# A change to a kernel

A Trainium2 kernel in raw Bass. Each change is traced through the code before it is run; then its result is given, and at the end why.

## The inputs

From the reference program:

~~~python
D_MODEL = 2048
BATCH = 1
SEQ = 256
DEPTH = 1
CHUNK = 64
PLE_DIM = 256
EPS = 1e-6
ATT_HEAD_DIM = 64
ATT_WIDTH = D_MODEL // 2
ATT_HEADS = ATT_WIDTH // ATT_HEAD_DIM
BAND_CHUNKS = 9
MAX_REL_DIST = 256
GLA_HEADS = 4
GLA_WIDTH = D_MODEL // 2
GLA_DV = GLA_WIDTH // GLA_HEADS
GLA_KEY_WIDTH = GLA_WIDTH // 2
GLA_DK = GLA_KEY_WIDTH // GLA_HEADS
GLA_GATE_RANK = 16
GLA_GATE_TAU = 16.0
MIX_WIDTH = ATT_WIDTH + GLA_WIDTH
IN_SPLITS = (ATT_WIDTH, ATT_WIDTH, ATT_WIDTH,
             GLA_KEY_WIDTH, GLA_KEY_WIDTH,
             GLA_WIDTH, GLA_WIDTH,
             GLA_GATE_RANK)
IN_PROJ_WIDTH = sum(IN_SPLITS)
D_FF = 5632
CONV_WIDTH = 3
HEAD_DIM = 64
A_Q_HEADS = 16
A_KV_HEADS = 4
A_GROUP = A_Q_HEADS // A_KV_HEADS
WINDOW = 128
B_HEADS = 16
BLOCK = 128
D_FF_2 = ((8 * D_MODEL // 3 + 255) // 256) * 256
A_Q_W = A_Q_HEADS * HEAD_DIM
A_KV_W = A_KV_HEADS * HEAD_DIM
B_W = B_HEADS * HEAD_DIM
IN_WIDTH = sum(IN_SPLITS_2)
_drawn_inputs = setup_inputs
def setup_inputs(seed=0):
    out = dict(first_inputs(seed))
    for name, value in second_inputs(seed + 1).items():
        if name != "x":
            out[name + "_2"] = value
    return out
def setup_inputs(seed=0):
    import zlib
    import numpy as np
    out = dict(_drawn_inputs(seed))
    spreads = {}
    factors = {'b_ffn_conv': 3.537,
     'norm_ple_w': 6.219,
     'norm_mix_g_2': 5.25,
     'sink_logits_2': 34.841,
     'norm_ffn_g_2': 4.071,
     'norm_final_g_2': 7.633}
    for name, (base, spread) in spreads.items():
        noise = np.random.default_rng([zlib.crc32(name.encode()), seed]).standard_normal(out[name].shape)
        drawn = base * np.exp(spread * noise) if base else spread * noise
        out[name] = __import__('jax').numpy.asarray(drawn.astype(out[name].dtype))
    for name, factor in factors.items():
        out[name] = (out[name] * factor).astype(out[name].dtype)
    return out
~~~

## The kernel

This version passes the check below. Parts that the changes do not touch are left out, as marked.

~~~python
from contextlib import ExitStack
import concourse.bass as bass
from concourse import mybir
F32 = mybir.dt.float32
F32R = mybir.dt.float32r
ACT = mybir.ActivationFunctionType
ALU = mybir.AluOpType
AXX = mybir.AxisListType.X
P = 128
T = 256
TB = T // P
D = 2048
KT = D // P
NT = 512
EPS = 1e-6
RING = 4
CHUNK_KT = 2
HD = 64
HEADS = 16
PAIRS = HEADS // 2
MAX_REL = 256
ATT_W = HEADS * HD
GLA_HEADS = 4
GLA_DK = 128
GLA_DV = 256
GLA_KW = GLA_HEADS * GLA_DK
GLA_W = GLA_HEADS * GLA_DV
RANK = 16
TAU = 16.0
LOOK = 64
QA1, KA1, VA1 = 0, ATT_W, 2 * ATT_W
QG1 = 3 * ATT_W
# ... lines 33 to 36 left out
FF = 5632
FKT = FF // P
# ... lines 39 to 42 left out
QB2, KB2, VB2 = 1536, 2560, 3584
GATES2 = 4608
C_IN1 = 0
C_OUT1 = C_IN1 + GATE1 // NT * 8
C_UP1 = C_OUT1 + D // NT * 8
C_DOWN1 = C_UP1 + 2 * FF // NT * 8
# ... lines 49 to 67 left out
G_X1 = 0
# ... lines 69 to 76 left out
N_IN1, N_F1, N_PLE, N_END1, N_IN2, N_F2, N_END2 = range(7)
# ... lines 78 to 80 left out
R_TILES = (10, 11)
GATE_SLOT, UP_SLOT, LOG_SLOT, DECAY_SLOT, GTURN_SLOT = 12, 15, 18, 24, 28
# ... lines 83 to 85 left out
W_TILE, S_TILE, IN2_TILES = 3, 9, 17
WINDOW_SLOTS = tuple(range(6, 38, 4))
STICK_TURN = 40
STICK_SLOTS = tuple(range(2, 34, 4))
TURN_IN, SECOND, WEIGHTS, WEIGH = -2, 1, 4, 6
def pair_at(starts, s):
    return starts.index(s) if s in starts else None
def banks(p):
    return 2 * (p % 2), 2 * (p % 2) + 1
# ... lines 95 to 102 left out
SCORES_FREE = 3 * P
SINK_FREE = SCORES_FREE + 4
NEG = -1e30
MASKED = -3e38
def pair(v, p):
    return v[p] if isinstance(v, tuple) else v
def two_blocks_kernel(nc, x, p, norm_mix_w, w_in, rel_bias, w_gate_up, b_gate, gla_norm_w, w_out, norm_ffn_w,
# ... lines 110 to 112 left out
    with ctx:
        def sem(name):
            return ctx.enter_context(nc.semaphore(name))
        place = [nc.sbuf_base + (-nc.sbuf_base) % 64]
        def sb(name, shape, dt=F32, at=None):
            size = 4
            for n in shape[1:]:
                size *= n
            size += -size % 64
            if at is None:
                at = place[0]
                place[0] += size
            else:
                ends.append(at + size)
            return nc.alloc_sbuf_tensor_at(name, shape, dt, offset=at)
# ... lines 128 to 136 left out
        A = sb("A", [P, KT, 2, T], F32R)
        AH, AL = A[:, :, 0, :], A[:, :, 1, :]
        WR = sb("WR", [P, RING, CHUNK_KT, NT])
        WH = sb("WH", [P, RING, CHUNK_KT, NT], F32R)
        WL = sb("WL", [P, RING, CHUNK_KT, NT], F32R)
        junk = sb("junk", [P, NT])
# ... lines 143 to 150 stand in the diff
        base = place[0] + (-place[0]) % 512
        assert stationary % 2048 == 0 and base % 512 == 0
        P1 = sb("P1", [P, TB, R_TILES[0] * NT], at=base)
        o1 = base + TB * R_TILES[0] * NT * 4
        late_a = base + QK_TILES[0] * NT * 4 + NT * 4
        late_b = late_a + R_TILES[0] * NT * 4
        LG = sb("LG", [P, TB, GLA_KW], at=late_a)
# ... lines 158 to 173 stand in the diff
        KI = sb("KI", [P, GLA_HEADS, T], at=o2 + 12288)
        ST = sb("ST", [P, 3, GLA_HEADS, GLA_DV], at=o2 + 16384)
        WGS = sb("WGS", [P, KT * 2 * RANK + P - 2 * RANK], F32R, at=o2 + 28672)
        wg_halves = WGS[:, 0:KT * 2 * RANK].rearrange("p (k h n) -> p k h n", h=2, n=RANK)
# ... lines 178 to 195 left out
        BL = sb("BL", [P, FKT, T], F32R, at=base + FKT * T * 4)
# ... lines 197 to 199 left out
        DG = sb("DG", [P, TB, P], at=o3 + 8192)
# ... lines 201 to 212 left out
        PQ = sb("PQ", [P, TB, GATES2], at=base)
# ... lines 214 to 225 left out
        rmax2 = sb("rmax2", [P, HEADS, 2], at=late_gates + 6656)
        sk = sb("sk", [P, HEADS], at=o4 + 32768)
        dist = sb("dist", [P, 2 * P], at=o4 + 32960)
        QK3 = sb("QK3", [P, PAIRS, 2, T], at=stationary + 16384)
# ... lines 230 to 236 stand in the diff
        ML = sb("ML", [P, KT, T], F32R, at=base + 16384)
        assert max(ends) <= nc.sbuf_usable_end, (max(ends), nc.sbuf_usable_end)
        acc = ctx.enter_context(nc.psum_tensor("acc", [P, 2, TB, NT], F32))
        tp = ctx.enter_context(nc.psum_tensor("tp", [P, 4, NT], F32))
        def acc_bank(n):
            return acc[:, n // 2, n % 2, :]
        w_loaded = [sem(f"w_loaded{s}") for s in range(RING)]
        hi_done, lo_done, chunk_used = sem("hi_done"), sem("lo_done"), sem("chunk_used")
        acc_free = [sem("acc_free0"), sem("acc_free1")]
        turned, turned_hi, turned_lo = sem("turned"), sem("turned_hi"), sem("turned_lo")
        x_in = [sem(f"x_in{n}") for n in range(KT // CHUNK_KT)]
        x_scaled, squared, sums, mean, root, inv_ready = (
            sem("x_scaled"), sem("squared"), sem("sums"), sem("mean"), sem("root"), sem("inv_ready"))
        norm_first, norms_in, convs_in, masks, mask_step = sem("norm_first"), sem("norms_in"), sem("convs_in"), sem("masks"), sem("mask_step")
        bias_in, bias_masked = sem("bias_in"), sem("bias_masked")
        qk_turned, qk_copied, qk_copied_v = sem("qk_turned"), sem("qk_copied"), sem("qk_copied_v")
# ... lines 253 to 257 left out
        gate_in, gate_pad, gate_hi, gate_lo, gate_pe, gate_v = (
            sem("gate_in"), sem("gate_pad"), sem("gate_hi"), sem("gate_lo"), sem("gate_pe"), sem("gate_v"))
        gla_in, logit_full, logit_step, softplus, la_done = (
            sem("gla_in"), sem("logit_full"), sem("logit_step"), sem("softplus"), sem("la_done"))
# ... lines 262 to 265 left out
        at_full, at_zero, at_copied, at_masked = sem("at_full"), sem("at_zero"), sem("at_copied"), sem("at_masked")
# ... lines 267 to 269 left out
        p_in, vec_turned, vec_ready = sem("p_in"), sem("vec_turned"), sem("vec_ready")
        u_low, u_ready, inv_spread, inv_row_full, inv_row_done = (
            sem("u_low"), sem("u_ready"), sem("inv_spread"), sem("inv_row_full"), sem("inv_row_done"))
        c_init, tap1, conv_done, gelu_done, h_ready, h_hi, h_lo = (
            sem("c_init"), sem("tap1"), sem("conv_done"), sem("gelu_done"),
            sem("h_ready"), sem("h_hi"), sem("h_lo"))
        hb_turned, hb_hi, hb_lo, g_mul = sem("hb_turned"), sem("hb_hi"), sem("hb_lo"), sem("g_mul")
        fw_in, sk_in, kd_done, sink_set = sem("fw_in"), sem("sk_in"), sem("kd_done"), sem("sink_set")
        o_full, o_hi, o_lo = sem("o_full"), sem("o_hi"), sem("o_lo")
        z_full, m_done, z_read, ez_done, ln_done, sp_done, arg_full, a_done, stick_pv = (
            sem("z_full"), sem("m_done"), sem("z_read"), sem("ez_done"), sem("ln_done"), sem("sp_done"),
            sem("arg_full"), sem("a_done"), sem("stick_pv"))
        def slices_of(count):
# ... lines 283 to 290 stand in the diff
        def evacuated(n):
            return acc_free[n % 2], A_IN1 + n // 2 + 1
# ... lines 293 to 298 stand in the diff
        def wide(v, shape):
            return v.to_broadcast(shape)
        def rows(w, kt, cols):
            return w[kt * P:(kt + CHUNK_KT) * P, cols].rearrange("(a p) n -> p a n", p=P)
# ... lines 303 to 305 left out
        def _(sp):
# ... lines 307 to 314 left out
            def load_narrow(w, kt, cols, base, j, it, per):
# ... lines 316 to 318 left out
                sp.dma_start(WR[:, n % RING].rearrange("p a (b n) -> p (a b) n", n=T),
                             w[kt * P:(kt + 4) * P, cols].rearrange("(a p) n -> p a n", p=P)
                             ).then_inc(w_loaded[n % RING], 16)
# ... lines 322 to 324 left out
            def plain(w, base, n0, n1):
                with sp.Fori(n0, n1) as n:
                    tile(w, n * NT, KT, base, 0, n, 8)
            sp.dma_start(norm_rows[0:KT, :], by_row(norm_mix_w)).then_inc(norm_first, 16)
            def load_x(n):
# ... lines 330 to 336 stand in the diff
                if n > 1:
                    load_x(n)
                load(w_in, CHUNK_KT * n, slice(QG1, QG1 + NT), C_IN1, n)
            def queries_and_keys(n, i):
                for q in range(KT // CHUNK_KT):
                    j = C_IN1 + 8 * n + q
                    sp.wait_ge(hi_done, j - RING + 1)
                    sp.wait_ge(lo_done, j - RING + 1)
# ... lines 345 to 387 left out
        def _(pool):
# ... lines 389 to 405 left out
            pool.wait_ge(x_in[2], 16)
# ... lines 407 to 412 left out
            pool.wait_ge(mask_step, 7)
            pool.memset(tri_le[0:LOOK, LOOK:P], 0.0).then_inc(masks, 1)
# ... lines 415 to 433 stand in the diff
                pool.tensor_tensor(U[:, n % 2], U[:, n % 2], wide(inv_row[:], [P, 2, T]), ALU.mult).then_inc(u_ready, 1)
            pool.wait_ge(h_lo, 1 + 2 * (FF // NT))
            pool.dma_start(pin[:], p.rearrange("(a p) n -> p a n", p=P)).then_inc(p_in, 16)
            pool.wait_ge(chunk_used, C_PROJ)
# ... lines 438 to 448 left out
            for tb in range(TB):
                for twin in range(2):
                    pool.tensor_copy(KD[:, tb, :, twin, :], PQ[:, tb, KA2:KA2 + KV_HEADS * HD]
                                     .rearrange("p (g d) -> p g d", d=HD)).then_inc(kd_done, 1)
# ... lines 453 to 455 left out
        def _(pe):
            def chunk(H, L, kt, base, j, a, first, last, it=None, per=0, into=acc):
                n = base + j
                if n:
                    pe.wait_ge(lo_done, (n if it is None else n + per * it) + 1)
# ... lines 461 to 466 stand in the diff
                        begin, end = first and k == 0, last and k == CHUNK_KT - 1
                        pe.matmul(o, H[:, kt + k, cols], WH[:, s, k], start=begin, stop=False)
                        pe.matmul(o, H[:, kt + k, cols], WL[:, s, k], start=False, stop=False)
                        mm = pe.matmul(o, L[:, kt + k, cols], WH[:, s, k], start=False, stop=end)
                mm.then_inc(chunk_used, 1)
            def tile(H, L, nk, base, j0, a, count, it=None, per=0, each=1, kt0=0, between=None, groups=None, into=acc):
# ... lines 473 to 479 stand in the diff
                        between(q)
            def turn(src, group, gs, ready=None, every=False):
                for g in gs:
                    n = group + g
                    if every:
                        pe.wait_ge(*ready(g))
                    elif ready is not None and g % 2 == 0:
                        pe.wait_ge(*ready(g // 2))
                    if n >= 4:
                        pe.wait_ge(turned_lo, n - 3)
                    for k in range(2):
                        for tb in range(TB):
                            mm = pe.transpose(tp[:, n % 4, k * T + tb * P:k * T + (tb + 1) * P],
                                              src(2 * g + k, tb), ident[:])
                    mm.then_inc(turned, 1)
            def x_cols(kt, tb):
                return X[:, tb, kt * P:(kt + 1) * P]
# ... lines 497 to 517 left out
            def half(h):
                return slice((h % 2) * HD, (h % 2 + 1) * HD)
            def scores(p, g, Q, K, k_at):
                for a, b, c in ((0, P, P), (P, T, T)):
                    for h in (2 * p, 2 * p + 1):
                        o = tp[:, banks(p)[h % 2], a:a + c]
                        mm = pe.matmul(o, Q[half(h), p, a:b], K[half(h), k_at(h), 0:c], start=True, stop=True)
                        if a:
                            mm.then_inc(s_full, 1)
            def turn_weights(p, g, B, extra=0):
                pe.wait_ge(p_scaled, 2 * g + 2)
                for h in range(2):
                    for b in range(3):
# ... lines 531 to 541 stand in the diff
                for n in range(count):
                    pe.matmul(acc_bank(2)[:, 0:P], neg_ones[:], neg_ones[:], start=True, stop=True)
            pe.wait_ge(ones_set, 1)
            keep_busy(3)
            pe.wait_ge(masks, 1)
            pe.wait_ge(norm_first, 16)
            pe.transpose(acc_bank(3)[:, 0:KT], norm_rows[0:KT, :], ident[0:KT, 0:KT]).then_inc(vec_turned, 1)
            def turn_convs(q):
# ... lines 550 to 556 left out
                for n in range(4):
                    mm = pe.transpose(acc_bank(2)[:, n * 2 * FKT:(n + 1) * 2 * FKT], conv_rows[:, n, :],
                                      ident[0:2 * FKT, 0:2 * FKT])
                mm.then_inc(vec_turned, 1)
            def x_landed(g):
                return x_in[g], 16
            def turn_next(q):
                turn_convs(q)
# ... lines 565 to 571 stand in the diff
                for b in range(4):
                    mm = pe.transpose(tp[:, bank, b * P:(b + 1) * P], block_of(b // TB, b % TB), ident[:])
                mm.then_inc(qk_turned, 1)
            def v_band(h, kb):
# ... lines 576 to 579 left out
            def gate_logits():
                pe.wait_ge(gate_lo, 1)
                for k in range(KT):
                    cols = slice(k * 2 * RANK, k * 2 * RANK + P)
                    mm = pe.matmul(tp[:, 0, :], WGS[:, cols], A[:, k].rearrange("p h t -> p (h t)"), start=(k == 0),
                                   stop=(k == KT - 1))
                mm.then_inc(gate_pe, 1)
            def gla_slot(s):
# ... lines 588 to 597 stand in the diff
                    pe.wait_ge(la_done, 1)
                    for tb in range(TB):
                        mm = pe.matmul(tp[:, tb, :], tri_gt[:], LA[:, tb, :], start=True, stop=True)
                    mm.then_inc(end_full, 1)
                elif s == DECAY_SLOT + 1:
                    for tb in range(TB):
                        for h in range(GLA_HEADS):
                            mm = pe.matmul(tp[:, 2 + h // 2, (h % 2) * T + tb * P:(h % 2) * T + (tb + 1) * P],
                                           LA[:, tb, h * P:(h + 1) * P], tri_le[:], start=True, stop=True)
                    mm.then_inc(cum_full, 1)
                elif GTURN_SLOT <= s < GTURN_SLOT + GLA_HEADS:
# ... lines 609 to 613 left out
                    for m, col in enumerate((QG_COL, KG_COL)):
                        for tb in range(TB):
                            mm = pe.transpose(tp[:, h, m * T + tb * P:m * T + (tb + 1) * P],
                                              P1[:, tb, col + h * P:col + (h + 1) * P], ident[:])
                    mm.then_inc(g_turned, 1)
                elif s in (STATE_SLOT, STATE_SLOT + 1):
# ... lines 620 to 623 left out
                    for h in range(2 * (s - STATE_SLOT), 2 * (s - STATE_SLOT) + 2):
                        for c in range(2):
                            rows_c = slice(c * LOOK, (c + 1) * LOOK)
                            mm = pe.matmul(tp[:, 2 * c + h // 2, (h % 2) * GLA_DV:(h % 2 + 1) * GLA_DV],
# ... lines 628 to 700 left out
            pe.wait_ge(o_lo, PAIRS)
            four_tiles(y1_cols, G_Y1 - 4, ZH, ZL, C_OUT1, A_OUT1, lambda n: (yg_done, n - 1), ahead=True,
                       after=turn_ahead(x_cols, G_F1, slices_of(A_OUT1), 2, 6))
            def narrow_tile(j0, a, count, it=None, between=None):
                pe.wait_ge(acc_free[a], count if it is None else count + 2 * it)
                for q in range(4):
                    n = C_UP1 + j0 + q
# ... lines 708 to 722 stand in the diff
            def both(kt):
                return A[:, kt].rearrange("p h t -> p (h t)")
            def last_groups(q):
                if q == 1:
                    turn(x_cols, G_F1, [6, 7], slices_of(A_OUT1))
                if q < 3:
                    pe.wait_ge(turned_lo, G_F1 + 2 * q + 4)
            def spread_inv(q):
                if q == 2:
                    pe.wait_ge(inv_spread, 1)
                    for tb in range(TB):
                        mm = pe.matmul(tp[:, 0, tb * P:(tb + 1) * P], neg_ones[:], DG[:, tb], start=True, stop=True)
# ... lines 735 to 775 left out
            def window_slot(s):
# ... lines 777 to 790 left out
                if p is not None:
                    pe.wait_ge(pt_copied, HEADS + 2 * p + 2)
                    weigh(p, PT2, v_window)
                q = s - STICK_TURN
                if q >= 0:
                    if q in (0, 2):
                        pe.wait_ge(o_lo, 2 * PAIRS - 1 + q // 2)
                    if q >= 4:
                        pe.wait_ge((qk_copied, qk_copied_v)[q % 2], PAIRS // 2 + 3 + (q - 4) // 2 + 1)
# ... lines 800 to 824 stand in the diff
                    arguments(p)
                p = pair_at(STICK_SLOTS, s)
                if p is not None:
                    pe.wait_ge((qk_copied, qk_copied_v)[p % 2], PAIRS // 2 + 3 + p // 2 + 1)
                    if p >= 2:
                        pe.wait_ge(o_lo, 2 * PAIRS + p - 1)
# ... lines 831 to 842 stand in the diff
            for n in range(S_TILE, IN2_TILES):
                tile(XH, XL, KT, C_IN2, 8 * n, n % 2, A_IN2 + n // 2,
                     between=lambda q: stick_slot(8 * (n - S_TILE) + q))
            pe.wait_ge(o_lo, 3 * PAIRS)
# ... lines 847 to 861 left out
            def turn_h(it, first):
                def go(q):
# ... lines 864 to 868 left out
                    for fb in range(4):
                        for tb in range(TB):
                            mm = pe.transpose(tp[:, fb // 2, (fb % 2) * T + tb * P:(fb % 2) * T + (tb + 1) * P],
# ... lines 872 to 908 left out
        def _(act):
            def hi(base, js, it=None, per=0):
                for j in js:
                    n = base + j
                    if n >= C_END:
                        continue
                    at = n if it is None else n + per * it
                    act.wait_ge(w_loaded[n % RING], 16 * landed(n) if it is None
                                else 16 * landed(n) + 16 * (per // RING) * it)
                    if it is not None or n >= RING:
                        act.wait_ge(chunk_used, at - RING + 1)
                    act.activation(WH[:, n % RING], WR[:, n % RING], ACT.Copy).then_inc(hi_done, 1)
            def turn(H, group, gs, w=None):
                for g in gs:
                    n = group + g
                    act.wait_ge(turned, n + 1)
                    if w is None:
                        last = act.activation(H[:, 2 * g:2 * g + 2, :].rearrange("p a t -> p (a t)"), tp[:, n % 4, :],
                                              ACT.Copy)
                    else:
                        for k in range(2):
                            last = act.activation(H[:, 2 * g + k, :], tp[:, n % 4, k * T:(k + 1) * T], ACT.Copy,
                                                  scale=gain(w, 2 * g + k))
                    last.then_inc(turned_hi, 1)
            def squares(ready, norm, slices=range(4)):
                for n in slices:
                    act.wait_ge(*ready(n))
                    if norm == 0 and n == 0:
                        act.wait_ge(sums_clear, 1)
                    if norm and n == 0:
                        act.wait_ge(sums, norm)
                    for tb in range(TB):
                        k = 8 * norm + 2 * n + tb
                        if k:
                            act.wait_ge(squared, k)
                        act.activation(junk[:], X[:, tb, n * NT:(n + 1) * NT], ACT.Square,
                                       accum_out=ss[:, tb, n:n + 1]).then_inc(squared, 1)
# ... lines 946 to 952 left out
            def start(base, H, group, w, ready, norm, done=0):
                for n in range(4):
                    hi_and_turn(base, 4 + n, H, group, [4 + n], w)
                    if n >= done:
                        squares(ready, norm, [n])
                if done:
                    hi(base, [8])
                sqrt_of(norm)
# ... lines 961 to 982 stand in the diff
                mid = P + extra
                act.wait_ge(s_neg, n + 1)
# ... lines 985 to 990 left out
            def copy_weights(p, g, B):
                for h in range(2):
# ... lines 993 to 995 left out
                    act.activation(B[:, h, :], tp[:, banks(p)[h], 0:3 * P], ACT.Copy).then_inc(pt_copied, 1)
            def out_hi(H, kt, p, g):
                act.wait_ge(o_full, g + 1)
                act.activation(H[:, kt, :], tp[:, banks(p)[0], 0:T], ACT.Copy).then_inc(o_hi, 1)
            def copy_pair(Q, K, m, p, bank):
                if m % 2 == 0:
                    act.wait_ge(qk_turned, m + 1)
# ... lines 1003 to 1016 stand in the diff
                    act.wait_ge(logit_step, 4)
                    act.activation(LG[:], LG[:], ACT.Exp).then_inc(softplus, 1)
                elif s == LOG_SLOT + 1:
# ... lines 1020 to 1214 left out
            def gates(n):
                a = (S_TILE + n) % 2
                act.wait_ge(chunk_used, C_IN2 + 8 * (S_TILE + n + 1))
                if n == 4:
                    act.wait_ge(o_full, 2 * PAIRS)
                for tb in range(TB):
# ... lines 1221 to 1228 stand in the diff
                if p is not None:
                    for h in (2 * p, 2 * p + 1):
                        act.wait_ge(arg_full, h + 1)
                        act.wait_ge(o_full, 2 * PAIRS + p)
                        act.activation(SA[:, h % 2, :], tp[:, banks(p)[h % 2], 0:3 * P], ACT.Exp).then_inc(a_done, 1)
                for late in range(2):
                    p = pair_at(STICK_SLOTS, s - late)
                    if p is not None:
                        h = 2 * p + late
                        act.wait_ge(z_read, h + 1)
# ... lines 1239 to 1249 stand in the diff
            hi(C_BR, range(28, 32))
            hi_and_turn(C_BR, 32, MH, G_M2, range(4))
            hi_and_turn(C_OUT2, 4, MH, G_M2, range(4, 8))
            hi(C_OUT2, range(8, 30))
# ... lines 1254 to 1293 left out
        def _(dve):
            def lo(base, js, it=None, per=0):
                for j in js:
                    n = base + j
                    if n >= C_END:
                        continue
                    at = n if it is None else n + per * it
                    dve.wait_ge(hi_done, at + 1)
                    dve.tensor_tensor(WL[:, n % RING], WR[:, n % RING], WH[:, n % RING].bitcast(F32),
                                      ALU.subtract).then_inc(lo_done, 1)
            def turn(H, L, group, gs, w=None):
                for g in gs:
                    n = group + g
                    dve.wait_ge(turned_hi, n + 1)
                    if w is None:
                        last = dve.tensor_tensor(L[:, 2 * g:2 * g + 2, :].rearrange("p a t -> p (a t)"), tp[:, n % 4, :],
                                                 H[:, 2 * g:2 * g + 2, :].bitcast(F32).rearrange("p a t -> p (a t)"),
                                                 ALU.subtract)
                    else:
                        for k in range(2):
                            last = dve.scalar_tensor_tensor(
                                L[:, 2 * g + k, :], tp[:, n % 4, k * T:(k + 1) * T], gain(w, 2 * g + k),
                                H[:, 2 * g + k, :].bitcast(F32), ALU.mult, ALU.subtract)
                    last.then_inc(turned_lo, 1)
# ... lines 1318 to 1347 left out
            dve.memset(neg_ones[:], -1.0).then_inc(ones_set, 1)
            dve.memset(smean[:], 0.0).then_inc(acc_free[0], 1)
            dve.memset(ss[:], 0.0).then_inc(sums_clear, 1)
# ... lines 1351 to 1359 stand in the diff
                turn(AH, AL, G_X1, [n], 0)
                lo(C_IN1, [n])
            lo(C_IN1, [8])
            dve.wait_ge(vec_turned, 2)
            dve.tensor_copy(gnw[:], acc_bank(3)[:, 6 * KT:6 * KT + GLA_DV // P]).then_inc(gnw_in, 1)
            dve.tensor_copy(vec[:, KT:6 * KT], acc_bank(3)[:, KT:6 * KT]).then_inc(vec_ready, 1)
            dve.tensor_copy(vec[:, 6 * KT:], acc_bank(2)[:, 0:8 * FKT]).then_inc(acc_free[1], 1)
            dve.wait_ge(vec_ready, 2)
# ... lines 1368 to 1390 left out
            def state(c, h, bank):
# ... lines 1392 to 1395 left out
                else:
                    dve.scalar_tensor_tensor(ST[:, c, h, :], ST[:, c - 1, h, :], EB[:, h, (c + 1) * LOOK - 1:(c + 1) * LOOK],
                                             upd, ALU.mult, ALU.add).then_inc(state_done, 1)
            def gla_slot(s):
                if s == GATE_SLOT - 2:
                    dve.wait_ge(gate_hi, 1)
                    dve.tensor_tensor(WGL, WG[:], WGH.bitcast(F32), ALU.subtract).then_inc(gate_lo, 1)
                elif s == GATE_SLOT:
                    dve.wait_ge(gate_pe, 1)
# ... lines 1405 to 1412 stand in the diff
                                                 ALU.mult, ALU.add).then_inc(logit_step, 1)
                elif s == UP_SLOT + 1:
# ... lines 1415 to 1548 left out
            def up1(it, split):
                for half in range(2):
# ... lines 1551 to 1564 left out
                    dve.tensor_tensor(BL[:, rows_h, :], CV[:, 0], BH[:, rows_h, :].bitcast(F32),
                                      ALU.subtract).then_inc(h_lo, 1)
                    split([j + 7])
            with dve.Fori(0, FF // NT) as i:
                up1(i, lambda js: lo(C_UP1, js, i, 16))
            def last_down():
                lo(C_DOWN1, range(70, 81))
# ... lines 1572 to 1579 stand in the diff
                    for tb in range(TB):
                        last = dve.tensor_copy(PP[:, tb, n * NT:(n + 1) * NT], acc[:, 0, tb, :])
                    last.then_inc(acc_free[0], 1)
                lo(C_PROJ, [4 + n])
# ... lines 1584 to 1681 left out
            for s in range(8 * (IN2_TILES - S_TILE)):
# ... lines 1683 to 1686 left out
                lo(C_IN2, [8 * S_TILE + 4 + s])
                for late in range(2):
                    p = pair_at(STICK_SLOTS, s - 1 - late)
                    if p is not None:
# ... lines 1691 to 1696 stand in the diff
            lo(C_BR, range(4, 8))
            dve.wait_ge(acc_free[0], A_BR[0])
            dve.wait_ge(acc_free[1], A_BR[1])
            def merge(n, second, first=None):
                ga, gb = PG[:, :, bass.ds(n * NT, NT)], PG[:, :, bass.ds(n * NT + D, NT)]
                dve.wait_ge(chunk_used, 8 * n + (C_BR + 4))
                dve.tensor_tensor(ga, acc[:, 0] if first is None else first, ga, ALU.mult).then_inc(acc_free[0], 1)
# ... lines 1704 to 1795 left out
~~~

## The check

Each version is built for the chip and then run in the instruction-level simulator with its race detector on. The run must end, and the outputs must be finite and agree with the reference within bounds. A version can fail by a data race, a semaphore race, a deadlock, NaN or inf, wrong values, a read of memory that it has not written, or a refusal by the build. The simulator fills memory that was never written with NaN and refuses most reads of bytes that still belong to an earlier tile.

## Change 1, to the kernel above

~~~diff
--- before.py
+++ after.py
@@ -143,8 +143,7 @@
         ident = sb("ident", [P, P])
         neg_tri = sb("neg_tri", [P, P])
         neg_ones = sb("neg_ones", [P, P])
-        ident_r = sb("ident_r", [P, P], F32R)
-        mask_r = sb("mask_r", [P, P], F32R)
+        neg_mask = sb("neg_mask", [P, P])
         smean = sb("smean", [P, TB])
         sroot = sb("sroot", [P, TB])
         inv = sb("inv", [P, 7, TB])
@@ -158,16 +157,17 @@
         LM = sb("LM", [P, TB, GLA_KW], at=late_a + 4096)
         glT = sb("glT", [2 * RANK, T], at=late_a + 8192)
         LA = sb("LA", [P, TB, GLA_KW], at=late_b)
-        wgu = sb("wgu", [2 * RANK, GLA_KW], at=late_b + 4096)
+        wgu = sb("wgu", [3 * 2 * RANK, GLA_KW], at=late_b + 4096)
         bgb = sb("bgb", [P, GLA_KW], at=late_b + 6144)
         tri_le = sb("tri_le", [P, P], at=late_a + 9216)
         tri_gt = sb("tri_gt", [P, P], at=late_a + 9728)
-        neg_mask = sb("neg_mask", [P, P], at=late_b + 9216)
         WG = sb("WG", [P, KT, RANK], at=late_b + 8192)
+        wgu_r = sb("wgu_r", [3 * 2 * RANK, GLA_KW], F32R, at=o1)
         EN = sb("EN", [P, GLA_HEADS, T], at=o1)
         AT = sb("AT", [P, TB * GLA_HEADS, P], at=o1 + 4096)
         BIAS = sb("BIAS", [P, HEADS, 3 * P], at=o1 + 8192)
         o2 = o1 + 32768
+        gl_r = sb("gl_r", [3 * 2 * RANK, T], F32R, at=o2)
         EB = sb("EB", [P, GLA_HEADS, T], at=o2)
         KE = sb("KE", [P, TB, GLA_KW], at=o2 + 4096)
         QD = sb("QD", [P, GLA_HEADS, T], at=o2 + 8192)
@@ -230,7 +230,13 @@
         QT3, KT3 = QK3[:, :, 0, :], QK3[:, :, 1, :]
         SM = sb("SM", [P, 4, SCORES_FREE], at=base)
         SE = sb("SE", [P, 4, SCORES_FREE], at=base + GATES2 * 4)
+        SEL = sb("SEL", [P, 4, SCORES_FREE], F32R, at=base)
         SA = sb("SA", [P, 2, SCORES_FREE], at=base + 6144)
+        SEH = sb("SEH", [P, 4, SCORES_FREE], F32R, at=base + GATES2 * 4 + 6144)
+        ident_r = sb("ident_r", [P, P], F32R, at=base + 9216)
+        mask_r = sb("mask_r", [P, 2, P], F32R, at=base + 9728)
+        ones_r = sb("ones_r", [P, P], F32R, at=base + 10752)
+        tri_r = sb("tri_r", [P, P], F32R, at=base + 11264)
         XH = sb("XH", [P, KT, T], F32R, at=o4)
         XL = sb("XL", [P, KT, T], F32R, at=o4 + 16384)
         MH = sb("MH", [P, KT, T], F32R, at=base)
@@ -283,8 +289,9 @@
             return lambda n: (acc_free[n % 2], pair(count, n % 2) + n // 2 + 1)
         def slices_scaled(first):
             return lambda n: (x_scaled, first + n + 1)
-        masks_r = sem("masks_r")
-        gate_half = sem("gate_half")
+        masks_r, sp_high, sp_split = sem("masks_r"), sem("sp_high"), sem("sp_split")
+        gate_half, gl_hi, up_hi, up_lo = sem("gate_half"), sem("gl_hi"), sem("up_hi"), sem("up_lo")
+        gl_lo = sem("gl_lo")
         m_ready = sem("m_ready")
         weighted, scaled_act, scaled_dve = sem("weighted"), sem("scaled_act"), sem("scaled_dve")
         inv_both, gnw_in = sem("inv_both"), sem("gnw_in")
@@ -293,6 +300,7 @@
         fg_in, out_done, last_added = sem("fg_in"), sem("out_done"), sem("last_added")
         rows_done, late_square, sums_clear = sem("rows_done"), sem("late_square"), sem("sums_clear")
         first_in, first_hi, first_lo, ones_set = sem("first_in"), sem("first_hi"), sem("first_lo"), sem("ones_set")
+        first_turned, first_xhi, first_xlo = sem("first_turned"), sem("first_xhi"), sem("first_xlo")
         block = ctx.enter_context(nc.Block())
         def gain(w, kt):
             return gnw[:, kt % 2:kt % 2 + 1] if w is gnw else nw[:, w, kt:kt + 1]
@@ -330,7 +338,6 @@
                 cols = slice(n * T, (n + 1) * T)
                 sp.dma_start(X[:, :, cols], x[:, cols].rearrange("(a p) n -> p a n", p=P)).then_inc(x_in[n], 16)
             load_x(0)
-            sp.dma_start(WR[:, 0, 0], w_in[0:P, QG1:QG1 + NT]).then_inc(first_in, 16)
             load_x(1)
             sp.dma_start(WR[:, 0, 1], w_in[P:2 * P, QG1:QG1 + NT]).then_inc(w_loaded[0], 16)
             for n in range(1, KT // CHUNK_KT):
@@ -415,19 +422,22 @@
             pool.memset(tri_gt[LOOK:P, 0:LOOK], 0.0).then_inc(masks, 1)
             pool.wait_ge(chunk_used, 3)
             pool.dma_start(WG[:], w_in[:, GATE1:GATE1 + RANK].rearrange("(k p) n -> p k n", p=P)).then_inc(gate_in, 16)
-            for half in range(2):
-                pool.dma_start(wgu[half * RANK:(half + 1) * RANK, :], w_gate_up).then_inc(gla_in, 16)
+            for copy in range(6):
+                pool.dma_start(wgu[copy * RANK:(copy + 1) * RANK, :], w_gate_up).then_inc(gla_in, 16)
             pool.dma_start(bgb[:], b_gate.partition_broadcast(P)).then_inc(gla_in, 16)
-            pool.wait_ge(chunk_used, 20)
-            pool.dma_start(BIAS[:], bass.AP(tensor=rel_bias.tensor, offset=1,
-                                            ap=[[1, P], [2 * MAX_REL + 1, HEADS], [1, 3 * P]])).then_inc(bias_in, 16)
-            pool.wait_ge(bias_in, 16)
-            pool.memset(BIAS[0:LOOK, :, P:P + LOOK], MASKED).then_inc(bias_masked, 1)
-            pool.wait_ge(bias_masked, 1)
             pool.memset(AT[:], 0.0).then_inc(at_zero, 1)
+            for n in range(4):
+                pool.wait_ge(chunk_used, 20 + 5 * n)
+                heads = slice(4 * n, 4 * n + 4)
+                pool.dma_start(BIAS[:, heads, :], bass.AP(tensor=rel_bias.tensor, offset=1 + 4 * n * (2 * MAX_REL + 1),
+                                                          ap=[[1, P], [2 * MAX_REL + 1, 4], [1, 3 * P]])
+                               ).then_inc(bias_in, 16)
+            pool.wait_ge(at_zero, 1)
             pool.wait_ge(at_copied, 1)
             pool.affine_select(out=AT[:], in_=AT[:], compare_op=ALU.is_ge, fill=0.0, base=0,
                                pattern=[[0, TB * GLA_HEADS], [1, P]], channel_multiplier=-1).then_inc(at_masked, 1)
+            pool.wait_ge(bias_in, 64)
+            pool.memset(BIAS[0:LOOK, :, P:P + LOOK], MASKED).then_inc(bias_masked, 1)
             pool.wait_ge(inv_row_done, 1)
             for n in range(4 * (FF // NT)):
                 pool.wait_ge(acc_free[n % 2], A_UP1 + n // 2 + 1)
@@ -461,6 +471,7 @@
                 for k in range(CHUNK_KT):
                     if n == 0:
                         pe.wait_ge(*((first_lo, 1), (lo_done, 1))[k])
+                        pe.wait_ge(*((first_xlo, 1), (turned_lo, 1))[k])
                     for tb in range(TB):
                         cols = slice(tb * P, (tb + 1) * P)
                         o, s = into[:, a, tb, :] if into is acc else into[:, tb, :], n % RING
@@ -473,7 +484,7 @@
                 if into is acc:
                     pe.wait_ge(acc_free[a], count if it is None else count + each * it)
                 for q in range(nk // CHUNK_KT):
-                    if groups is not None:
+                    if groups is not None and base + j0 + q:
                         pe.wait_ge(turned_lo, groups + kt0 // 2 + q + 1)
                     chunk(H, L, kt0 + CHUNK_KT * q, base, j0 + q, a, q == 0, q == nk // CHUNK_KT - 1, it, per, into)
                     if between is not None:
@@ -531,11 +542,11 @@
                         col = b * P + (extra if b else 0)
                         mm = pe.transpose(tp[:, banks(p)[h], b * P:(b + 1) * P], B[:, h, col:col + P], ident[:])
                     mm.then_inc(pt_full, 1)
-            def weigh(p, B, v_of):
+            def weigh(p, B, v_of, at=(0, T)):
                 o = tp[:, banks(p)[0], :]
                 for kb in range(TB):
                     for h in range(2):
-                        mm = pe.matmul(o[half(h), kb * P:T], v_of(2 * p + h, kb), B[:, h, kb * T:kb * T + T - kb * P],
+                        mm = pe.matmul(o[half(h), kb * P:T], v_of(2 * p + h, kb), B[:, h, at[kb]:at[kb] + T - kb * P],
                                        start=(kb == 0), stop=(kb == 1), skip_group_check=True)
                 mm.then_inc(o_full, 1)
             def keep_busy(count):
@@ -565,7 +576,13 @@
                 if q < 6:
                     turn(x_cols, G_X1, [2 + q], x_landed, True)
             keep_busy(2)
-            turn(x_cols, G_X1, range(2), x_landed, True)
+            pe.wait_ge(x_in[0], 16)
+            for k in range(CHUNK_KT):
+                for tb in range(TB):
+                    mm = pe.transpose(tp[:, 0, k * T + tb * P:k * T + (tb + 1) * P], x_cols(k, tb), ident[:])
+                mm.then_inc(turned if k else first_turned, 1)
+            keep_busy(3)
+            turn(x_cols, G_X1, [1], x_landed, True)
             keep_busy(1)
             tile(AH, AL, KT, C_IN1, 0, 0, A_IN1, groups=G_X1, between=turn_next)
             def turn_four(m, block_of, bank):
@@ -588,10 +605,11 @@
                 if s == GATE_SLOT:
                     gate_logits()
                 elif s == UP_SLOT:
-                    pe.wait_ge(gate_v, 1)
-                    pe.wait_ge(gla_in, 48)
+                    pe.wait_ge(gl_lo, 1)
+                    pe.wait_ge(gl_hi, 2)
+                    pe.wait_ge(up_lo, 1)
                     for tb in range(TB):
-                        mm = pe.matmul(tp[:, 2 + tb, :], glT[:, tb * P:(tb + 1) * P], wgu[:], start=True, stop=True)
+                        mm = pe.matmul(tp[:, 2 + tb, :], gl_r[:, tb * P:(tb + 1) * P], wgu_r[:], start=True, stop=True)
                     mm.then_inc(logit_full, 1)
                 elif s == DECAY_SLOT:
                     pe.wait_ge(masks, 5)
@@ -708,15 +726,24 @@
                     pe.wait_ge(lo_done, (n if it is None else n + 16 * it) + 1)
                     high = WH[:, n % RING].rearrange("p a (b n) -> p (a b) n", n=T)
                     low = WL[:, n % RING].rearrange("p a (b n) -> p (a b) n", n=T)
-                    for k in range(4):
-                        kt = 4 * q + k
-                        for f in range(2):
-                            o, cols = acc[:, a, f, :], slice(f * P, (f + 1) * P)
-                            if kt == 0:
-                                pe.matmul(o, high[:, k, cols], both(kt), start=True, stop=False)
-                            pe.matmul(o[:, 0:T], low[:, k, cols], AH[:, kt], start=False, stop=False)
-                            if kt:
-                                mm = pe.matmul(o, high[:, k, cols], both(kt), start=False, stop=(kt == KT - 1))
+                    places = [(k, f) for k in range(4) for f in range(2)]
+                    def remainders():
+                        for k, f in places:
+                            mm = pe.matmul(acc[:, a, f, 0:T], low[:, k, f * P:(f + 1) * P], AH[:, 4 * q + k], start=False,
+                                           stop=False)
+                        return mm
+                    def rounded():
+                        for k, f in places:
+                            kt = 4 * q + k
+                            mm = pe.matmul(acc[:, a, f, :], high[:, k, f * P:(f + 1) * P], both(kt), start=(kt == 0),
+                                           stop=(kt == KT - 1))
+                        return mm
+                    if q % 2 == 0:
+                        rounded()
+                        mm = remainders()
+                    else:
+                        remainders()
+                        mm = rounded()
                     mm.then_inc(chunk_used, 1)
                     if between is not None:
                         between(q)
@@ -800,25 +827,23 @@
                     turn_four(PAIRS + 6 + q,
                               lambda b, tb: PQ[:, tb, (QB2, KB2)[b] + q * P:(QB2, KB2)[b] + (q + 1) * P], q % 4)
             def logits(p):
-                for a, b, c in ((0, P, 0), (P, T, T)):
+                for a, b, c in ((0, P, P), (P, T, 0)):
                     for h in (2 * p, 2 * p + 1):
                         z = tp[:, banks(p)[h % 2], c:c + T - a]
                         pe.matmul(z, KT3[half(h), p, a:b], QT3[half(h), p, a:T], start=(a == 0), stop=False,
                                   skip_group_check=True)
                 for h in range(2):
-                    z = tp[:, banks(p)[h], :]
-                    pe.matmul(z[:, 0:3 * P].rearrange("p (b q) -> p b q", q=P)[:, 0:3:2, :], ident_r[:],
-                              wide(mask_r[:, None, :], [P, 2, P]), start=False, stop=True,
-                              skip_group_check=True).then_inc(z_full, 1)
+                    pe.matmul(tp[:, banks(p)[h], 0:T], ident_r[:], mask_r[:].rearrange("p b q -> p (b q)"), start=False,
+                              stop=True, skip_group_check=True).then_inc(z_full, 1)
             def arguments(p):
                 for h in (2 * p, 2 * p + 1):
-                    pe.wait_ge(sp_done, h + 1)
+                    pe.wait_ge(sp_split, h + 1)
                     z, i = tp[:, banks(p)[h % 2], :], h % 4
-                    pe.matmul(z[:, P:T], neg_ones[:], SE[:, i, T:3 * P], start=False, stop=False, skip_group_check=True)
-                    pe.matmul(z[:, T:3 * P], neg_tri[:], SE[:, i, T:3 * P], start=False, stop=False,
-                              skip_group_check=True)
-                    pe.matmul(z[:, 0:T], neg_tri[:], SE[:, i, 0:T], start=False, stop=True,
-                              skip_group_check=True).then_inc(arg_full, 1)
+                    for S in (SEH, SEL):
+                        pe.matmul(z[:, T:3 * P], ones_r[:], S[:, i, 0:P], start=False, stop=False, skip_group_check=True)
+                        mm = pe.matmul(z[:, 0:3 * P], tri_r[:], S[:, i, :], start=False, stop=(S is SEL),
+                                       skip_group_check=True)
+                    mm.then_inc(arg_full, 1)
             def stick_slot(s):
                 p = pair_at(STICK_SLOTS, s - WEIGHTS)
                 if p is not None:
@@ -831,12 +856,12 @@
                     elif p == 0:
                         pe.wait_ge(qk_copied, PAIRS // 2 + 7)
                         pe.wait_ge(qk_copied_v, PAIRS // 2 + 7)
-                        pe.wait_ge(masks_r, 1)
+                        pe.wait_ge(masks_r, 5)
                     logits(p)
                 p = pair_at(STICK_SLOTS, s - WEIGH)
                 if p is not None:
                     pe.wait_ge(a_done, 2 * p + 2)
-                    weigh(p, SA, lambda h, kb: PQ[:, kb, VB2 + h * HD:VB2 + (h + 1) * HD])
+                    weigh(p, SA, lambda h, kb: PQ[:, kb, VB2 + h * HD:VB2 + (h + 1) * HD], (P, 0))
             for n in range(W_TILE, S_TILE):
                 tile(XH, XL, KT, C_IN2, 8 * n, n % 2, A_IN2 + n // 2,
                      between=lambda q: window_slot(8 * (n - W_TILE) + q))
@@ -961,22 +986,28 @@
             def plain(base, n_it, per=16):
                 with act.Fori(0, n_it) as i:
                     hi(base, range(4, 4 + per), i, per)
+            act.dma_start(WR[:, 0, 0], w_in[0:P, QG1:QG1 + NT]).then_inc(first_in, 16)
             act.preload_act_table_set("sqrt_and_others")
+            act.wait_ge(vec_ready, 1)
+            act.wait_ge(first_turned, 1)
+            act.activation(AH[:, 0, :], tp[:, 0, 0:T], ACT.Copy, scale=gain(0, 0)).then_inc(first_xhi, 1)
             act.wait_ge(first_in, 16)
             act.activation(WH[:, 0, 0], WR[:, 0, 0], ACT.Copy).then_inc(first_hi, 1)
-            act.wait_ge(vec_ready, 1)
-            for n in range(4):
+            act.wait_ge(turned, 1)
+            act.wait_ge(first_xlo, 1)
+            act.activation(AH[:, 1, :], tp[:, 0, T:2 * T], ACT.Copy, scale=gain(0, 1)).then_inc(turned_hi, 1)
+            act.wait_ge(w_loaded[0], 16)
+            act.activation(WH[:, 0, 1], WR[:, 0, 1], ACT.Copy).then_inc(hi_done, 1)
+            def x_squares(n):
+                squares(lambda n: (turned, G_X1 + 2 * n + 2), N_IN1, [n])
+            for n in range(1, 8):
                 turn(AH, G_X1, [n], 0)
-                if n == 0:
-                    act.wait_ge(w_loaded[0], 16)
-                    act.activation(WH[:, 0, 1], WR[:, 0, 1], ACT.Copy).then_inc(hi_done, 1)
-                else:
-                    hi(C_IN1, [n])
-            for n in range(4):
-                turn(AH, G_X1, [4 + n], 0)
-                hi(C_IN1, [4 + n])
-                squares(lambda n: (turned, G_X1 + 2 * n + 2), N_IN1, [n])
-            hi(C_IN1, range(8, 10))
+                hi(C_IN1, [n])
+                if n in (2, 4, 6):
+                    x_squares(n // 2 - 1)
+            hi(C_IN1, [8])
+            x_squares(3)
+            hi(C_IN1, [9])
             sqrt_of(N_IN1)
             hi(C_IN1, range(10, 12))
             def exps(n, h, S, B, M, R, extra=0):
@@ -1003,14 +1034,16 @@
                     act.activation(Q[:, p, :], tp[:, bank, 0:T], ACT.Copy, scale=HD ** -0.5)
                     act.activation(K[:, p, :], tp[:, bank, T:2 * T], ACT.Copy).then_inc(qk_copied, 1)
             def gla_slot(s):
-                if s == GATE_SLOT - 3:
-                    act.wait_ge(masks, 5)
-                    act.activation(ident_r[:], ident[:], ACT.Copy)
-                    act.activation(mask_r[:], neg_mask[:], ACT.Copy).then_inc(masks_r, 1)
-                elif s == GATE_SLOT - 2:
+                if s == GATE_SLOT - 2:
                     act.wait_ge(gate_in, 16)
                     act.wait_ge(gate_pad, 1)
                     act.activation(WGH, WG[:], ACT.Copy).then_inc(gate_hi, 1)
+                elif s == GATE_SLOT:
+                    act.wait_ge(gla_in, 16 * 7)
+                    act.activation(wgu_r[:], wgu[:], ACT.Copy).then_inc(up_hi, 1)
+                    act.wait_ge(gate_v, 1)
+                    for copy in (0, 2):
+                        act.activation(gl_r[copy * 2 * RANK:(copy + 1) * 2 * RANK, :], glT[:], ACT.Copy).then_inc(gl_hi, 1)
                 elif s == LOG_SLOT - 1:
                     act.preload_act_table_set("natural_log_exp_and_others")
                 elif s == LOG_SLOT:
@@ -1221,8 +1254,14 @@
                     last = act.activation(PG[:, tb, n * NT:(n + 1) * NT], acc[:, a, tb, :], ACT.Sigmoid,
                                           scale=inv[:, N_IN2, tb:tb + 1])
                 last.then_inc(acc_free[a], 1)
-                if 8 * n < STICK_SLOTS[-1] + WEIGHTS:
+                if 8 * n + 9 < STICK_SLOTS[-1] + WEIGHTS:
                     act.preload_act_table_set("natural_log_exp_and_others")
+            act.wait_ge(qk_turned, 2 * PAIRS + 6)
+            act.activation(ident_r[:], ident[:], ACT.Copy).then_inc(masks_r, 1)
+            act.activation(ones_r[:], neg_ones[:], ACT.Copy).then_inc(masks_r, 1)
+            act.activation(tri_r[:], neg_tri[:], ACT.Copy).then_inc(masks_r, 1)
+            for n in range(2):
+                act.activation(mask_r[:, n, :], neg_mask[:], ACT.Copy).then_inc(masks_r, 1)
             for s in range(8 * (IN2_TILES - S_TILE)):
                 hi(C_IN2, [8 * S_TILE + 4 + s])
                 p = pair_at(STICK_SLOTS, s - WEIGHTS)
@@ -1239,11 +1278,17 @@
                         act.activation(SE[:, h % 4, :], SE[:, h % 4, :], ACT.Exp).then_inc(ez_done, 1)
                         act.wait_ge(ez_done, h + 1)
                         act.activation(SE[:, h % 4, :], SE[:, h % 4, :], ACT.Ln, bias=1.0).then_inc(ln_done, 1)
+                    p = pair_at(STICK_SLOTS, s - 2 - late)
+                    if p is not None:
+                        h = 2 * p + late
+                        act.wait_ge(sp_done, h + 1)
+                        act.activation(SEH[:, h % 4, :], SE[:, h % 4, :], ACT.Copy).then_inc(sp_high, 1)
                 p = pair_at(STICK_SLOTS, s - WEIGH)
                 if p is not None:
                     out_hi(AH, PAIRS + p, p, 2 * PAIRS + p)
-                if s % 8 == 7:
-                    gates(s // 8)
+                if s % 8 == 1 and s > 8:
+                    gates(s // 8 - 1)
+            gates(IN2_TILES - S_TILE - 1)
             hi(C_BR, range(4, 12))
             with act.Fori(1, D // NT - 1) as i:
                 hi(C_BR, range(4, 12), i, 8)
@@ -1351,9 +1396,14 @@
             dve.memset(WGS[:, KT * 2 * RANK:].bitcast(F32), 0.0).then_inc(gate_pad, 1)
             dve.wait_ge(vec_turned, 1)
             dve.tensor_copy(vec[:, 0:KT], acc_bank(3)[:, 0:KT]).then_inc(vec_ready, 1)
+            dve.wait_ge(first_xhi, 1)
+            dve.scalar_tensor_tensor(AL[:, 0, :], tp[:, 0, 0:T], gain(0, 0), AH[:, 0, :].bitcast(F32), ALU.mult,
+                                     ALU.subtract).then_inc(first_xlo, 1)
             dve.wait_ge(first_hi, 1)
             dve.tensor_tensor(WL[:, 0, 0], WR[:, 0, 0], WH[:, 0, 0].bitcast(F32), ALU.subtract).then_inc(first_lo, 1)
-            turn(AH, AL, G_X1, [0], 0)
+            dve.wait_ge(turned_hi, 1)
+            dve.scalar_tensor_tensor(AL[:, 1, :], tp[:, 0, T:2 * T], gain(0, 1), AH[:, 1, :].bitcast(F32), ALU.mult,
+                                     ALU.subtract).then_inc(turned_lo, 1)
             dve.wait_ge(hi_done, 1)
             dve.tensor_tensor(WL[:, 0, 1], WR[:, 0, 1], WH[:, 0, 1].bitcast(F32), ALU.subtract).then_inc(lo_done, 1)
             for n in range(1, 8):
@@ -1405,8 +1455,16 @@
                     dve.tensor_copy(glT[:], tp[0:2 * RANK, 0, 0:T]).then_inc(gate_half, 1)
                     dve.wait_ge(gate_half, 1)
                     dve.tensor_tensor(glT[:], tp[0:2 * RANK, 0, T:2 * T], glT[:], ALU.add).then_inc(gate_v, 1)
+                    w_low = slice(2 * 2 * RANK, 3 * 2 * RANK)
+                    dve.wait_ge(up_hi, 1)
+                    dve.tensor_tensor(wgu_r[w_low, :], wgu[w_low, :], wgu_r[w_low, :].bitcast(F32),
+                                      ALU.subtract).then_inc(up_lo, 1)
+                elif s == GATE_SLOT + 1:
+                    dve.wait_ge(gl_hi, 1)
+                    dve.tensor_tensor(gl_r[2 * RANK:2 * 2 * RANK, :], glT[:], gl_r[0:2 * RANK, :].bitcast(F32),
+                                      ALU.subtract).then_inc(gl_lo, 1)
                 elif s == UP_SLOT:
-                    dve.wait_ge(gla_in, 48)
+                    dve.wait_ge(gla_in, 16 * 7)
                     dve.wait_ge(logit_full, 1)
                     for tb in range(TB):
                         dve.scalar_tensor_tensor(LG[:, tb, :], tp[:, 2 + tb, :], inv[:, N_IN1, tb:tb + 1], bgb[:],
@@ -1572,8 +1630,9 @@
                 turn(PTH, PTL, G_P, [0])
                 lo(C_DOWN1, [81])
                 lo_and_turn(C_DOWN1, 82, AH, AL, G_PLE, range(4), 2)
-                lo(C_DOWN1, range(86, 92))
+                lo(C_DOWN1, range(86, 91))
             residuals(C_DOWN1, FKT // 2, last_down, first=8)
+            lo(C_DOWN1, [91])
             for n in range(D // NT):
                 if n % 2 == 0:
                     dve.wait_ge(chunk_used, C_PROJ + n + 1)
@@ -1691,6 +1750,13 @@
                         h = 2 * p + late
                         dve.wait_ge(ln_done, h + 1)
                         dve.tensor_tensor(SE[:, h % 4, :], SE[:, h % 4, :], SM[:, h % 4, :], ALU.add).then_inc(sp_done, 1)
+                for late in range(2):
+                    p = pair_at(STICK_SLOTS, s - 2 - late)
+                    if p is not None:
+                        h = 2 * p + late
+                        dve.wait_ge(sp_high, h + 1)
+                        dve.tensor_tensor(SEL[:, h % 4, :], SE[:, h % 4, :], SEH[:, h % 4, :].bitcast(F32),
+                                          ALU.subtract).then_inc(sp_split, 1)
                 p = pair_at(STICK_SLOTS, s - WEIGH)
                 if p is not None:
                     out_lo(AH, AL, PAIRS + p, p, 2 * PAIRS + p)
~~~

### Trace

**Step 1, the hunks in order.**
- `ident_r` and `mask_r` leave the linear area; `neg_mask` enters it.
- `wgu` grows to 96 rows; new `wgu_r` at `o1`, `gl_r` at `o2`.
- New `SEL` over `SM`, `SEH`, and `ident_r`, `mask_r`, `ones_r`, `tri_r` over `PQ`.
- New semaphores `sp_high`, `sp_split`, `gl_hi`, `up_hi`, `up_lo`, `gl_lo`, `first_turned`, `first_xhi`, `first_xlo`.
- The first `WR` DMA moves from SP to Activation.
- Pool: six `wgu` copies, early `AT` memset, `BIAS` in four DMAs, its mask later.
- PE: chunk 0 waits, `groups` guard, `weigh` offsets, the first x group turned in halves of `tp` bank 0, F32R gate matmul, `narrow_tile` order, `logits` layout, `arguments`.
- Act: start sequence, gate splits, mask copies, `SEH`, later `gates`.
- DVE: start sequence, gate splits, `lo` 91 moved, `SEL`.

**Step 2, space.** The linear area loses 1024 bytes and gains 512. `base` is rounded to 512, so it does not rise. From `base`: `SM`/`SEL` 0–6144, `SA` to 9216, `ident_r` to 9728, `mask_r` to 10752, `ones_r` to 11264, `tri_r` to 11776. `SEH` spans 24576–30720. All lie inside `PQ` (36864 bytes).

**Step 3, are those `PQ` bytes dead?** In row tb=0, bytes 9216–11776 are columns 2304–2944: query blocks 6 and 7 and key blocks 0–2. In row tb=1, `SEH` covers columns 1536–3072. Values start at column 3584, untouched. Turns m = 14..21 read the old data, and `act.wait_ge(qk_turned, 2 * PAIRS + 6)` is 22, reached after m=21 in window slot 47. That wait closes it. The turn of q=6 needs `qk_copied` 9, the copy of m=16, made by Activation; those slots are in left-out lines. Five `masks_r` increments meet the wait of 5.

**Step 4, stick layout.** For a=0, keys 0:128 by queries 0:256 land in columns 128:384 with start. For a=128, keys 128:256 land in 0:128, whose bits the start cleared, so they overwrite. Both diagonal blocks sit in 0:256, where the mask is added. `ones_r` adds block 1 (`S[:, i, 0:P]`) into 256:384, the block-0 keys for late queries; `tri_r` covers all 384. `weigh` with `(P, 0)` takes 128:384 for kb=0 and 0:128 for kb=1. The algebra agrees.

**Step 5, pipeline for pair 0 at slot 2.** Activation takes Exp/Ln of heads 0 and 1 at slots 2 and 3; DVE sums at 3 and 4; Activation writes `SEH` at 4 and 5; DVE writes `SEL` at 4 and 5; PE runs `arguments(0)` at 6 after `sp_split` 2. No cycle. Does `SM` of head 4 overwrite `SEL` of head 0 early? `z_full` of pair 2 follows `arguments(0)` on PE, and matmuls complete in order. The `SM` writer's wait is left out, but it needs those logits.

**Step 6, gates.** `gates(0)` moves to slot 9 and `gates(6)` to 57; `gates(7)` follows the loop. PE needs the bank again at slot 16, so slot 9 suffices. The preload holds for n=3 (33 < 34), before the Exp of slot 34.

**Step 7, gate projection.** Rows 0:32 and 64:96 of `gl_r` are high, 32:64 low; `wgu_r` is high, high, low. The product is hi·hi + lo·hi + hi·lo. Start partitions are 0, 32 and 64, and the two inputs of each DVE subtract share a quadrant. Seven DMAs make 112. Activation increments `up_hi` before waiting on `gate_v`, while DVE increments `gate_v` before waiting on `up_hi`: no cycle. PE waits `gl_hi` 2, `gl_lo` and `up_lo`.

**Step 8, Pool.** `bias_masked` now follows the wait on `at_copied`. Whether any attention slot needs the bias before `at_copied` depends on left-out lines; no fault is shown. `AT` is cleared earlier, with `at_zero` waited before the select.

**Step 9, narrow tile and lo 91.** At q=0 `rounded` issues both starts, in banks f=0 and f=1, before `remainders`. At q=3 the stop comes last. Chunk 91 is only split later, before PE's fourth projection chunk, while the residuals wait on earlier tiles.

**Step 10, the start.** Chunk 0 waits `first_lo`, `first_xlo`, then `lo_done` 1 and `turned_lo` 1, so skipping `groups` there is covered. Activation reaches `turned` n+1 for n=2..7 behind chunks 0..5, whose splits come earlier in its program. `x_squares(0)` waits `turned` 2, which implies both x slices.

**Step 11, bank 0 during the split turn.** PE writes `tp[:, 0, k * T + tb * P:...]`. For k=0 it fills columns 0:256 and increments `first_turned`. It goes straight on to k=1, columns 256:512. `tp` is `[P, 4, NT]` fp32, 2048 bytes per index, so both halves are one bank over all quadrants. What keeps readers out while k=1 is written? Activation waits `vec_ready` 1 and `first_turned` 1, then reads `tp[:, 0, 0:T]`. `vec_ready` comes from an earlier transpose and says nothing about k=1. `turned` 1 is waited only afterwards. DVE's first read waits only `first_xhi`, also not ordered after k=1. No wait separates the k=1 transposes from Activation's read. The Trainium skill's PSUM page says a TensorE write and a ScalarE access in one bank × quadrant collide even at disjoint columns, and that guarding must be by bank. PE issues two more transposes immediately after the signal, so an overlap is likely as well as allowed. `act.wait_ge(first_xlo, 1)` keeps Activation and DVE apart in this bank, but nothing does so for PE.

**Step 12, weighing.** The arithmetic, slots and waits elsewhere close on the printed lines; the bias order and some region owners are unseen. The one fault shown is the unordered PE write beside the Activation read in `tp` bank 0, at the very beginning, so it is met first. Some doubt remains over whether the detector tracks banks or only bytes, since the columns are disjoint. The forecast is a PSUM bank conflict, reported as a data race.

Verdict before the run: it fails with a data race (chance of passing: 40 in 100).

### Result

The version failed with a data race.

~~~text
PsumBankConflict: PSUM bank conflict (core 0): Activation READ(tp) and the earlier PE WRITE(tp) both use PSUM bank 4, partitions 0-31, and nothing orders them: the earlier instruction is PE instruction #10 and engine Activation is only synchronized with PE instructions through #8.
Prior Instruction I-2181 :  PE Matmult out=[dt.float32@tp_set+384:[[2048, 128], [1, 128]]] in=[dt.float32@ident_58_set:[[128, 128], [1, 128]], dt.float32@X_52_set+2176:[[4096, 128], [1, 128]]] start_tensor_calc=True stop_tensor_calc=True is_transpose=True tile_size=(128, 128) tile_position=(0, 0)  update:S[turned]++1
Current Instruction I-11549 : ACT Activation wait:S[first_turned]>=1 out=[dt.float32r@A_53_set:[[8192, 128], [1, 256]]] in=[dt.float32@tp_set:[[2048, 128], [1, 256]], 0, dt.float32@vec_49_set:[[448, 128], [1, 1]], 0] func=ActivationFunctionType.Copy  update:S[first_xhi]++1
~~~

## Trying a fix

Step 11 found it: `S[first_turned]` orders Activation only through PE #8, while PE #10 (`tp_set+384`, `S[turned]`) writes the same PSUM bank 4. The halves need separate banks. `tp` bank 2 keeps the early start, and chunk 0 waits `turned_lo` 1 before group 2 reuses it.

~~~diff
--- before.py
+++ after.py
@@ -580,5 +580,5 @@
             for k in range(CHUNK_KT):
                 for tb in range(TB):
-                    mm = pe.transpose(tp[:, 0, k * T + tb * P:k * T + (tb + 1) * P], x_cols(k, tb), ident[:])
+                    mm = pe.transpose(tp[:, 2 * k, k * T + tb * P:k * T + (tb + 1) * P], x_cols(k, tb), ident[:])
                 mm.then_inc(turned if k else first_turned, 1)
             keep_busy(3)
@@ -996,5 +996,5 @@
             act.wait_ge(turned, 1)
             act.wait_ge(first_xlo, 1)
-            act.activation(AH[:, 1, :], tp[:, 0, T:2 * T], ACT.Copy, scale=gain(0, 1)).then_inc(turned_hi, 1)
+            act.activation(AH[:, 1, :], tp[:, 2, T:2 * T], ACT.Copy, scale=gain(0, 1)).then_inc(turned_hi, 1)
             act.wait_ge(w_loaded[0], 16)
             act.activation(WH[:, 0, 1], WR[:, 0, 1], ACT.Copy).then_inc(hi_done, 1)
@@ -1403,5 +1403,5 @@
             dve.tensor_tensor(WL[:, 0, 0], WR[:, 0, 0], WH[:, 0, 0].bitcast(F32), ALU.subtract).then_inc(first_lo, 1)
             dve.wait_ge(turned_hi, 1)
-            dve.scalar_tensor_tensor(AL[:, 1, :], tp[:, 0, T:2 * T], gain(0, 1), AH[:, 1, :].bitcast(F32), ALU.mult,
+            dve.scalar_tensor_tensor(AL[:, 1, :], tp[:, 2, T:2 * T], gain(0, 1), AH[:, 1, :].bitcast(F32), ALU.mult,
                                      ALU.subtract).then_inc(turned_lo, 1)
             dve.wait_ge(hi_done, 1)
~~~

PE now fills bank 2 while Activation reads bank 0. Group 1 goes to bank 1, and group 2 follows chunk 0, which has waited for both DVE subtracts. Group 4 returns to bank 0 only after `turned_lo` 1. No memory or count changes. The remaining risk is a later fault that the early stop hid, chiefly the later `bias_masked` or an unseen owner of reused bytes; passing is more likely than not. Chance of passing: 80 in 100.

The patched version failed with a data race.

~~~text
RaceCondition: Serialization hazard (Pool instruction with Q7 core 0 writing SBUF partitions 64-79 then Pool instruction with Q7 core 4 writing SBUF partitions 64-79): the earlier instruction is Pool instruction #27 and engine Pool is only synchronized with Pool instructions through #15 when the current instruction issues; two Q7 cores both reading, or both writing, the same 16 SBUF partitions at the same time can corrupt data and hang the Pool engine (seen on trn2 hardware). Make the Pool engine wait for the earlier instruction's completion before it issues the current one.
Earlier instruction:
I-2032 :  PL Memset out=[dt.float32@tri_gt_73_set+8192:[[128, 64], [1, 64]]] mode=Const constant=0  update:S[masks]++1
Current instruction:
I-2042 :  PL Memset out=[dt.float32@AT_77_set:[[1024, 128], [1, 1024]]] mode=Const constant=0  update:S[at_zero]++1
~~~

### A second try, on top of the first

The first fault is gone: the `AT` memset waits `chunk_used` 3, beyond the opening transposes, and now shows a fault it hid. Pool #27 clears `tri_gt[LOOK:P, 0:LOOK]`; cores count from partition 64, so core 0 writes 64-79. The `AT` memset starts at partition 0, so core 4 writes 64-79. Pool knows its own work only through #15. Program order does not separate the cores. The change set this off by moving the memset ahead of the bias waits and removing Activation's early `act.wait_ge(masks, 5)`, whose order `chunk_used` 20 likely carried back to Pool. Pool must wait for #27. PE waits `masks` 5 before using `tri_gt`, whose clearing is Pool's last `masks` increment, so 5 covers it. The printed select and `BIAS` memset also start at partition 0 and follow.

~~~diff
--- before.py
+++ after.py
@@ -426,4 +426,5 @@
                 pool.dma_start(wgu[copy * RANK:(copy + 1) * RANK, :], w_gate_up).then_inc(gla_in, 16)
             pool.dma_start(bgb[:], b_gate.partition_broadcast(P)).then_inc(gla_in, 16)
+            pool.wait_ge(masks, 5)
             pool.memset(AT[:], 0.0).then_inc(at_zero, 1)
             for n in range(4):
~~~

All five `masks` increments precede the new wait on Pool, so it adds no cycle, and it orders the `tri_gt` clear before `AT` and every later Pool instruction. The memset stays early. No bytes move. What remains open is a later fault: the bias mask behind `at_copied`, the new stick buffers inside `PQ`, or a wait lost with the removed Activation slot. The printed waits close, so passing is more likely. Chance of passing: 77 in 100.

The patched version passed the check.

The pass confirms both repairs together. No chip ran the patched version. Both faults are cured: the turned halves have separate banks, and Pool waits before clearing `AT`. That the lost `masks` wait protected `AT` was a guess at left-out lines; a printed wait, `pool.wait_ge(bias_masked, 1)`, stood directly before that memset. That five `masks` increments precede the new wait, the clear of `tri_gt` among them, also rested partly on left-out lines; the pass bears it out. `act.wait_ge(first_xlo, 1)` is now needless and still holds back Activation's bank 2 read; on the printed lines it could go.

## Why change 1 failed

First fault: the PSUM rule in step 11 decides it. In the passing kernel `turn` incremented `turned` once, after all four transposes; Activation waited on it, and DVE on Activation's `turned_hi`.

Second fault: the Trainium skill's GPSIMD page says that consecutive Pool instructions are not a barrier between Q7 cores, so here the `AT` memset needed a wait on the `tri_gt` clear's completion. Cores are counted from the operand's start partition, so two memsets with different starts can put two cores on the same 16 partitions.

In the passing kernel Pool waited on `bias_masked`, its own memset issued after the `tri_gt` clear, just before clearing `AT`. An instruction completes only when all eight cores are done, so that wait covered the clear too. The change removed that wait from Pool and put the `AT` memset before the `BIAS` DMAs and the `BIAS` memset.

A chip would be harmed where the accesses overlap: the PSUM page reports `PSUM_COLLISION` and mostly wrong data for colliding readers, and two cores on the same partitions are a real hazard on trn2.

The trace in hindsight. Step 11 decided the first fault. Step 12's doubt, "whether the detector tracks banks or only bytes", is settled for that pair: a bank conflict is reported at disjoint columns. Step 12 is wrong that this was "the one fault shown" and that the waits elsewhere close: step 8 noted the earlier `AT` memset but did not ask which Pool work must finish before it. Steps 3, 5 and 8 rested partly on left-out lines; the pass of the patched version shows no fault there.

To carry over. When a group of TensorE writes gets an earlier semaphore so that another engine can start on its first part, check that the writes still to come target a different PSUM bank or quadrant from the early access; disjoint columns do not help.
